# A change to a kernel

A Trainium2 kernel in raw Bass. Each change is traced through the code before it is run; then its result is given, and at the end why.

## The inputs

From the reference program:

~~~python
D_MODEL = 1024
BATCH = 1
SEQ = 256
DEPTH = 2
CHUNK = 64
Q_BLOCK = 128
NORM_EPS = 1e-6
NEG_INF = -1e30
N_EVEN = (DEPTH + 1) // 2
N_ODD = DEPTH // 2
RWKV_HEAD_DIM = 64
RWKV_WIDTH = D_MODEL // 2
RWKV_HEADS = RWKV_WIDTH // RWKV_HEAD_DIM
DECAY_LORA = 64
ICLR_LORA = 64
GATE_LORA = 160
RWKV_GN_EPS = 1e-5 * RWKV_HEAD_DIM
RWKV_SPLITS = (RWKV_WIDTH, 2 * RWKV_WIDTH, 3 * RWKV_WIDTH,
               3 * RWKV_WIDTH + DECAY_LORA, 3 * RWKV_WIDTH + DECAY_LORA + ICLR_LORA)
RWKV_COLS = 3 * RWKV_WIDTH + DECAY_LORA + ICLR_LORA + GATE_LORA
S5_WIDTH = D_MODEL - RWKV_WIDTH
S5_GROUP = 16
S5_GROUPS = S5_WIDTH // S5_GROUP
S5_STATE = 64
S5_DT_MIN = 1e-3
S5_DT_MAX = 1e-1
IN_COLS = RWKV_COLS + S5_WIDTH
MIX_WIDTH = RWKV_WIDTH + S5_WIDTH
DIFF_HEAD_DIM = 64
DIFF_V_DIM = 2 * DIFF_HEAD_DIM
DIFF_HEADS = D_MODEL // DIFF_V_DIM
DIFF_WIDTH = DIFF_HEADS * DIFF_V_DIM
MEM_LEN = 256
MEM_HEADS = 4
MEM_HEAD_DIM = D_MODEL // MEM_HEADS
D_FF = 2816
N_EXPERTS = 8
TOP_K = 2
def setup_inputs(seed=0):
    out = dict(first_inputs(seed))
    for name, value in second_inputs(seed + 1).items():
        if name != "x":
            out[name + "_2"] = value
    return out
def setup_inputs(seed=0):
    import zlib
    import numpy as np
    out = dict(_drawn_inputs(seed))
    spreads = {}
    factors = {'norm_xattn': 4.277,
     'norm_mem': 3.4,
     'xa_q_gain': 3.645,
     'xa_k_gain': 3.684,
     'rw_k_k': 7.463,
     's5_lam_re': 200.0,
     's5_b_glu': 2.719,
     'da_lam_q1': 25.817,
     'q_norm_2': 3.664,
     'conv_b_2': 5.832,
     'da_q_gain': 4.366,
     'da_k_gain': 4.727,
     'da_lam_k2': 4.632,
     'da_sub_gain': 4.121,
     'moe_b_router': 16.68}
    for name, (base, spread) in spreads.items():
        noise = np.random.default_rng([zlib.crc32(name.encode()), seed]).standard_normal(out[name].shape)
        drawn = base * np.exp(spread * noise) if base else spread * noise
        out[name] = jnp.asarray(drawn.astype(out[name].dtype))
    for name, factor in factors.items():
        out[name] = (out[name] * factor).astype(out[name].dtype)
    return out
~~~

## The kernel

This version passes the check below. Parts that the changes do not touch are left out, as marked.

~~~python
from contextlib import ExitStack
import numpy as np
import concourse.bass as bass
from concourse import mybir
F32 = mybir.dt.float32
F32R = mybir.dt.float32r
ALU = mybir.AluOpType
ACT = mybir.ActivationFunctionType
AX_X = mybir.AxisListType.X
P = 128
T = 256
TT = T // P
D = 1024
DT = D // P
EPS = 1e-6
LAMBDA_INIT = 0.8 - 0.6 * float(np.exp(-0.3))
RING = 7
CHUNK = 2048
D_FF = 2816
FT = D_FF // P
# ... lines 21 to 25 left out
SPLITS = 3
CROWD = P
LN2 = float(np.log(2.0))
LN_EXP = "natural_log_exp_and_others"
# ... lines 30 to 52 left out
    rows = [strict, upto, folded, -upto]
    half = np.arange(64)
# ... lines 55 to 58 left out
    rows.append(np.tile(np.eye(64, dtype=f), (2, 1)))
    c["chunk_masks"] = np.concatenate(rows, 1)
    half = 16
# ... lines 62 to 80 left out
        self.sem, self.base, self.total = sem, 0, 0
    def tick(self, n=1):
        self.total += n
        return n
    def at(self, n):
        return self.base + n
class Chunk:
    def __init__(self, slot, use, src, dst, pos):
        self.slot, self.use, self.src, self.dst, self.pos = slot, use, src, dst, pos
        self.release = None
def build(nc, ins, out, stop):
    with ExitStack() as ctx:
# ... lines 93 to 95 left out
        def sig(name):
            if name not in signals:
                signals[name] = Signal(ctx.enter_context(nc.semaphore(name)))
            return signals[name]
# ... lines 100 to 105 left out
        ident = sb("ident", P)
# ... lines 107 to 112 left out
        both = ctx.enter_context(nc.psum_tensor("bank01", [P, 2, 512], F32))
        bank = [both[:, 0], both[:, 1]]
# ... lines 115 to 117 left out
        EPS_COL, ZERO_COL, GN_COL, RS_COL, NLAM, ONE_COL, HALFPI = range(7)
# ... lines 119 to 138 left out
        tiles_done = sig("tiles_done")
        landed = [sig(f"landed{i}") for i in range(RING)]
        phases = [0]
        block = ctx.enter_context(nc.Block())
# ... lines 143 to 147 left out
                def _(eng):
                    eng.drain().then_inc(fence.sem, 1)
                    eng.wait_ge(fence.sem, n)
# ... lines 151 to 186 left out
        def ordered(eng, s, ins_):
            ins_.then_inc(s.sem, s.tick())
            eng.wait_ge(s.sem, s.total)
        act_own, dve_own = sig("act_own"), sig("dve_own")
        def stay_on(pe, b, count):
            for _ in range(count):
                pe.matmul(bank[b][:, 0:P], ones[:], ones[:], start=True, stop=True)
        COLS = {}
        loads = []
        at = [0]
        def vec(name, src, n, w=P, rep=1):
# ... lines 198 to 230 left out
        at[0] = 2 * P
# ... lines 232 to 236 left out
        for a, n, off, w, src in loads:
# ... lines 238 to 242 left out
        def colv(name, n=1, off=0):
            a = COLS[name] + off
            return col[:, a:a + n]
        W_AT = SCRATCH - 2 * SPLITS * CHUNK
        XP_AT = W_AT - 2 * DT * T
        OP_AT = XP_AT - 2 * DT * T
        NORM_AT = OP_AT - 5 * T - 8
# ... lines 250 to 253 left out
        x_plain = scratch[:, XP_AT:XP_AT + DT * T].rearrange("p (a b) -> p a b", a=DT)
        x_log, x_root = (scratch[:, NORM_AT + i * T:NORM_AT + (i + 1) * T] for i in range(2))
        x_col = scratch[:, NORM_AT + 2 * T:NORM_AT + 2 * T + 8]
        x_sum = scratch[:, NORM_AT + 2 * T + 8:NORM_AT + 3 * T + 8]
        x_sq = scratch[:, NORM_AT + 3 * T + 8:NORM_AT + 5 * T + 8].rearrange("p (a b) -> p a b", a=2)
        def rebase():
            for s in signals.values():
                s.base = s.total
# ... lines 262 to 278 left out
            def upper(self, act, n):
                if n >= len(self.chunks):
                    return
                c = self.chunks[n]
                act.wait_ge(landed[c.slot].sem, 16 * (c.use + 1))
                old = self.behind.get(n, n - SPLITS)
                if old >= 0 and n not in self.homes:
                    act.wait_ge(tiles_done.sem, self.done[old])
                act.activation(self.home(n)[0], ring[:, c.slot], ACT.Copy)\
                   .then_inc(self.rounded.sem, self.rounded.tick())
            def lower(self, dve, n):
                if n >= len(self.chunks):
                    return
                c = self.chunks[n]
                dve.wait_ge(self.rounded.sem, n + 1)
                hi, lo = self.home(n)
                dve.tensor_tensor(lo, ring[:, c.slot], hi.bitcast(F32), ALU.subtract)\
                   .then_inc(self.rest.sem, self.rest.tick())
                c.release = (self.rest.sem, n + 1)
            def need(self, pe, n):
                pe.wait_ge(self.rest.sem, n + 1)
        weights = Weights()
        evicted = sig("tiles_evicted")
        tile_no = [0]
# ... lines 303 to 328 left out
        def wide_rows(pe, c, half, banks, x, between=None):
# ... lines 330 to 349 left out
        def gather_squares(count=DT):
            flow["x_hi"], flow["x_lo"], flow["gathered"] = x_hi.base, x_lo.base, x_gathered.base + count - 1
            @block.gpsimd
            def _(pool):
                for n in range(1, count):
                    pool.wait_ge(x_squared.sem, x_squared.at(n + 1))
                    if n > 1:
                        pool.wait_ge(x_gathered.sem, x_gathered.at(n - 1))
                    pool.tensor_tensor(x_sum, x_sum, x_sq[:, n % 2], ALU.add).then_inc(x_gathered.sem, x_gathered.tick())
        def carry_hi(act, n, gain, plain, parts=x_parts):
            act.activation(x_plain[:, n] if plain else parts[:, 0, n], h[:, n], ACT.Copy, scale=gain(n))\
               .then_inc(x_hi.sem, x_hi.tick())
        def carry_square(act, n):
            if n >= 3:
                act.wait_ge(x_gathered.sem, x_gathered.at(n - 2))
            act.activation(x_sq[:, n % 2] if n else x_sum, h[:, n], ACT.Square).then_inc(x_squared.sem, x_squared.tick())
        def carry_lo(dve, n, gain, plain, parts=x_parts):
            if not plain:
                dve.wait_ge(x_hi.sem, x_hi.at(n + 1))
                dve.scalar_tensor_tensor(out=parts[:, 1, n], in0=h[:, n], scalar=gain(n),
                                         in1=parts[:, 0, n].bitcast(F32), op0=ALU.mult, op1=ALU.subtract)\
                   .then_inc(x_lo.sem, x_lo.tick())
# ... lines 372 to 404 left out
        def out_and_carry(c0, ready, gain, plain=False, early=None, begun=None, last_square=True):
# ... lines 406 to 436 left out
            def _(act):
                for n in range(DT):
                    act.wait_ge(evicted.sem, first + n + 1)
                    carry_hi(act, n, gain, plain)
                    carry_square(act, n)
                    if n == 0 and early is not None:
                        early(act)
                    if n % 2:
                        weights.upper(act, c0 + n // 2 + SPLITS)
# ... lines 446 to 448 left out
            def _(dve):
                for b in range(4):
                    dve.wait_ge(tiles_done.sem, made[b])
                    dve.tensor_tensor(h[:, 2 * b:2 * b + 2], banks[b][:, :].rearrange("p (a b) -> p a b", a=2),
                                      h[:, 2 * b:2 * b + 2], ALU.add).then_inc(h_new.sem, h_new.tick())
                    if b < 3 and used_up[b] is not None:
                        weights.lower(dve, used_up[b])
                    for q in range(2):
                        carry_lo(dve, 2 * b + q, gain, False)
                weights.lower(dve, used_up[3])
            @block.scalar
            def _(act):
                for b in range(4):
                    if b < 3 and used_up[b] is not None:
                        weights.upper(act, used_up[b])
                    act.wait_ge(h_new.sem, h_new.at(b + 1))
                    for q in range(2):
                        carry_hi(act, 2 * b + q, gain, False)
                    for q in range(2):
                        carry_square(act, 2 * b + q)
                weights.upper(act, used_up[3])
# ... lines 470 to 668 left out
            def _(pool):
                pool.memset(no_bias, 0.0).then_inc(cleared.sem, cleared.tick())
# ... lines 671 to 792 left out
        def up_and_down(xp, acts, c0, free, ready, after=None, wide=False, begin=None, emptied=None,
                        by_token=None, halves_from=None):
# ... lines 795 to 897 left out
        def swiglu(plan_, gain_next):
# ... lines 899 to 906 left out
            NT, HALVES = 2 * FT, 2
# ... lines 908 to 932 left out
            def _(pool):
                for i in range(0, FT, 2):
                    for j in (i, i + 1):
                        pool.wait_ge(gated.sem, gated.at(j + 1))
                        if j >= 2:
                            pool.wait_ge(multiplied.sem, multiplied.at(j - 1))
                        pool.tensor_tensor(sgr[:, j % 2], sg[:, j % 2], x_root, ALU.mult)\
                            .then_inc(widened.sem, widened.tick())
                    for j in (i, i + 1):
                        rest_of_act(pool, j, prod, acts)
# ... lines 943 to 973 left out
            def _(act):
                act.dma_start(dst, ins[name]).then_inc(s_.sem, s_.tick(16))
# ... lines 976 to 990 left out
            def _(pool):
                pool.memset(kz, 0.0).then_inc(cleared.sem, cleared.tick())
                pool.wait_ge(consts_in.sem, consts_in.at(16))
                for hd in range(DT):
                    pool.tensor_scalar(bias[:, hd], distance, -8.0 * 2.0 ** (-8.0 * (hd + 1) / DT), None, ALU.mult)\
                        .then_inc(cleared.sem, cleared.tick())
# ... lines 997 to 1141 left out
            def _(act):
                for n in range(DT):
                    act.wait_ge(arrived.sem, n // 2 + 1)
                    carry_hi(act, n, gain, False)
                    carry_square(act, n)
                weights.upper(act, first_chunk + 2)
            @block.vector
            def _(dve):
                weights.lower(dve, first_chunk + 2)
            gather_squares()
            flow["x_lo"] = carried
        def out_to_banks(c0, ready, y):
            rebase()
            made = []
# ... lines 1156 to 1171 left out
            def upper(act, b):
                weights.upper(act, c0 + b + SPLITS)
                if b == 2:
                    weights.upper(act, c0 + 3 + SPLITS)
            def lower(dve, b):
                weights.lower(dve, c0 + b + SPLITS)
                if b == 2:
                    weights.lower(dve, c0 + 3 + SPLITS)
            down_sums(made, y, upper, lower, False)
        def down_sums(made, y, upper=None, lower=None, load=True):
            rebase()
            pairs = [y[:, 2 * b:2 * b + 2] for b in range(4)]
            sums = bank[tile_no[0] % 4][:, 0:T]
# ... lines 1185 to 1198 left out
            def _(dve):
                for b in range(3):
                    if b:
                        dve.wait_ge(x_squared.sem, x_squared.at(b + 1))
                        if b > 1:
                            dve.wait_ge(x_gathered.sem, x_gathered.at(b - 1))
                        dve.tensor_tensor(pairs[0], pairs[0], pairs[b], ALU.add)\
                           .then_inc(x_gathered.sem, x_gathered.tick())
                    if lower:
                        lower(dve, b)
            @block.tensor
            def _(pe):
                pe.wait_ge(x_gathered.sem, x_gathered.at(2))
                for q in range(2):
                    pe.matmul(sums, ones[:], y[:, q], start=q == 0, stop=False)
                pe.wait_ge(x_squared.sem, x_squared.at(4))
                for q in range(2):
                    mm = pe.matmul(sums, ones[:], y[:, 6 + q], start=False, stop=q == 1)
                mm.then_inc(x_summed.sem, x_summed.tick())
                stay_on(pe, (tile_no[0] + 1) % 4, 13)
        def add_y(y, root, post, after, src=None):
            added, scaled = sig("h_added"), sig("y_scaled")
# ... lines 1221 to 1237 left out
        def add_and_carry(y, post, gain, left):
            root = x_rooted.total
            rebase()
            added = sig("h_added")
            add_y(y, root, post, lambda dve, n: carry_lo(dve, n, gain, False), down_bank)
            @block.vector
            def _(dve):
                weights.lower(dve, left)
            @block.scalar
            def _(act):
                for n in range(DT):
                    act.wait_ge(added.sem, added.at(n + 1))
                    carry_hi(act, n, gain, False)
                    carry_square(act, n)
                weights.upper(act, left)
            gather_squares()
        def add_and_begin(y, post, gain, left, x_first):
            root = x_rooted.total
            rebase()
            added = sig("h_added")
            add_y(y, root, post, lambda dve, n: carry_lo(dve, n, gain, False, x_first), down_bank)
            @block.vector
            def _(dve):
                weights.lower(dve, left + 1)
                weights.lower(dve, left + 2)
            @block.scalar
            def _(act):
                for n in range(DT):
                    act.wait_ge(added.sem, added.at(n + 1))
                    carry_hi(act, n, gain, False, x_first)
                    carry_square(act, n)
                weights.upper(act, left + 1)
                weights.upper(act, left + 2)
            gather_squares()
        def hybrid_chunks(l):
# ... lines 1273 to 1279 left out
            p_ = {"c": of(1152, 1408), "fv": weights.add(wide_chunks(w, (2336, 2726)))}
# ... lines 1281 to 1289 left out
        def hybrid(l, plan_, wide):
# ... lines 1291 to 1308 left out
            cq, ckv, sq, log = take(2, T), take(1, T), take(3, T), take(2, T)
            release(OP_AT + DT * T)
            cos, sin, swap, upto, fox, row_f = take(T), take(T), take(P), take(T), take(4), take(6)
            root, gates = take(2, T), take(4, TT, 6)
# ... lines 1313 to 1315 left out
            squared, summed, rooted, normed = sig("squared"), sig("summed"), sig("rooted"), sig("normed")
            gate_ready = sig("gate_ready")
            @block.scalar
            def _(act):
                act.dma_start(row_f, ins["b_f_2"][l:l + 1].to_broadcast([P, 6])).then_inc(consts_in.sem, consts_in.tick(16))
# ... lines 1321 to 1346 left out
            def _(pool):
                pool.wait_ge(evicted.sem, base + place["kr", 0] + 1)
                pool.memset(spread, 0.0).then_inc(cleared.sem, cleared.tick())
# ... lines 1350 to 1416 left out
            def _(act):
                root_x(act, rows=True, load=l == 0)
                weights.upper(act, used_up["cq", 1] + SPLITS)
                for kind, n in order:
                    key = (kind, n)
                    if kind in ("cq", "ckv"):
                        i = n if kind == "cq" else 2
                        act.wait_ge(evicted.sem, base + place[key] + 1)
                        act.activation(sq[:, i], cq[:, n] if kind == "cq" else ckv[:, 0], ACT.Square)\
                           .then_inc(squared.sem, squared.tick())
# ... lines 1427 to 1435 left out
                    if key == ("fv", 0):
                        act.wait_ge(summed.sem, summed.at(1))
                        for i, (b, div) in enumerate(((bank[6], 256), (bank[5], P))):
                            act.activation(log[:, i], b[:, 0:T], ACT.Ln, scale=1.0 / div, bias=misc[:, EPS_COL:EPS_COL + 1])\
                               .then_inc(act_own.sem, act_own.tick())
                        act.wait_ge(act_own.sem, act_own.total)
                        for i in range(2):
                            act.activation(root[:, i], log[:, i], ACT.Exp, scale=-0.5).then_inc(rooted.sem, rooted.tick())
# ... lines 1444 to 1449 left out
            def _(dve):
                dve.wait_ge(x_rooted.sem, x_rooted.at(1))
                for kind, n in order:
# ... lines 1453 to 1455 left out
                    if key == ("fv", 0):
                        dve.wait_ge(consts_in.sem, consts_in.total)
                        dve.wait_ge(rooted.sem, rooted.at(2))
# ... lines 1459 to 1499 left out
                    else:
                        to, slot = {"cq": (cq, n), "ckv": (ckv, 0), "kr": (mq, 4), "ak": (ak, n)}[kind]
# ... lines 1502 to 1513 left out
                    if key == ("fq", 0):
# ... lines 1515 to 1518 left out
                        for t in range(TT):
                            for c in range(2):
                                to = spread[:, t].rearrange("p j (s r x) -> p j s r x", s=2, r=2)[:, :, 1 - c, :, 0]
# ... lines 1522 to 1532 left out
            bias = memn[:, 0:6]
# ... lines 1534 to 1551 left out
        def attend_rows(pairs, last, o_rows, ready, begin):
# ... lines 1553 to 1556 left out
            turned, moved, mixed, stored, inverted = sig("turned"), sig("moved"), sig("mixed"), sig("out_copied"), sig("inverted")
# ... lines 1558 to 1569 left out
            def turn_o(pe, m):
# ... lines 1571 to 1573 left out
                for t in range(TT):
                    mm = pe.transpose(o_bank(m)[:, t * P:(t + 1) * P], o_rows[:, t, m * P:(m + 1) * P], ident[:])
                mm.then_inc(o_turned.sem, o_turned.tick())
            @block.tensor
            def _(pe):
                pe.wait_ge(*ready)
                for n in range(N + 7):
# ... lines 1581 to 1591 left out
                    if 2 <= n < N + 2:
# ... lines 1593 to 1597 left out
                        for q in range(2):
                            for kt in range(kts):
                                i = q * kts + kt
                                mm = pe.transpose(bank[4 + j % 2][:, i * P:(i + 1) * P], p[:, j % 3, q, kt * P:(kt + 1) * P],
                                                  ident[:])
                        mm.then_inc(turned.sem, turned.tick())
# ... lines 1604 to 1628 left out
            def _(dve):
                for n in range(N + 7):
# ... lines 1631 to 1636 left out
                    if n < N:
# ... lines 1638 to 1640 left out
                        for q, (_, scale, bias, _) in enumerate(pairs[n][2]):
                            nk = (pairs[n][1] + 1) * P
                            dve.tensor_tensor_reduce(out=shifted[:, n % 2, q, 0:nk], in0=scores(n, q), in1=bias, scale=-scale,
                                                     scalar=3e38, op0=ALU.add, op1=ALU.min,
                                                     accum_out=least[:, n % 4, q:q + 1]).then_inc(soft_in.sem, soft_in.tick())
# ... lines 1646 to 1655 left out
            def _(act):
                for n in range(N + 7):
# ... lines 1658 to 1661 left out
                    if 2 <= n < N + 2:
                        j = n - 2
                        nk = 2 * (pairs[j][1] + 1) * P
                        act.wait_ge(turned.sem, turned.at(j + 1))
# ... lines 1666 to 1669 left out
                    if n < N:
                        nk = (pairs[n][1] + 1) * P
                        for q in range(2):
                            act.wait_ge(soft_in.sem, soft_in.at(2 * n + q + 1))
                            if n >= 3 and q == 0:
                                act.wait_ge(turned.sem, turned.at(n - 2))
                            act.activation(p[:, n % 3, q, 0:nk], shifted[:, n % 2, q, 0:nk], ACT.Exp, bias=least[:, n % 4, q:q + 1],
# ... lines 1677 to 1679 left out
        BEGUN = 8
        def conv_ffn(l, plan_, gain, x_first):
            rebase()
            c0, start = plan_["ffn"], tile_no[0]
            end = c0 + FT + FT // 2
# ... lines 1685 to 1691 left out
            based, convolved, gelu, multiplied = (sig(n) for n in ("based", "convolved", "gelu", "multiplied"))
            scaled, normed = sig("y_scaled"), sig("normed")
            acts_hi, acts_lo = sig("acts_hi"), sig("acts_lo")
            NT = 2 * FT
            def taps(j, n):
                return colv(f"conv_{j}", 1, 2 * (n // 4) + n % 2 + FT * (n // 2 % 2))
# ... lines 1698 to 1700 left out
                if n >= 8:
                    pe.wait_ge(convolved.sem, convolved.at(n - 7))
                elif bank_of(n) == 7:
                    pe.wait_ge(x_rooted.sem, x_rooted.at(1))
            def turn_h(pe):
                pe.wait_ge(convolved.sem, convolved.at(NT))
                for t in range(TT):
                    for n in range(DT):
# ... lines 1709 to 1721 stand in the diff
            def _(act):
                root_x(act)
                weights.upper(act, c0 + SPLITS + 2)
                for n in range(NT + 2):
                    i = 2 * (n // 4) + n % 2
                    if n < NT:
                        if n < BEGUN:
                            act.wait_ge(scaled.sem, scaled.at(n + 1))
# ... lines 1730 to 1734 left out
                        act.activation(u[:, n % 4], bank[bank_of(n)][:, 0:T], ACT.Identity, scale=taps(f"w{l}2", n),
                                       bias=taps(f"b{l}", n)).then_inc(based.sem, based.tick())
                        if n == 0:
                            for k in range(DT):
                                act.wait_ge(normed.sem, normed.at(k + 1))
                                act.activation(x_parts[:, 0, k], xf[:, k % 4], ACT.Copy).then_inc(x_hi.sem, x_hi.tick())
                        if n % 4 >= 2:
                            act.wait_ge(convolved.sem, convolved.at(n - 1))
                            if i >= 2:
                                act.wait_ge(multiplied.sem, multiplied.at(i - 1))
                            act.activation(gl[:, i % 2], u[:, n % 4 - 2], ACT.Gelu_apprx_tanh)\
# ... lines 1746 to 1752 stand in the diff
                    if n >= 4 and n % 4 < 2:
# ... lines 1754 to 1760 stand in the diff
                dve.wait_ge(tiles_done.sem, marks[n])
                dve.tensor_tensor(ps, ps, x_root, ALU.mult).then_inc(scaled.sem, scaled.tick())
            def rest_of_x(dve, n):
                dve.wait_ge(x_hi.sem, x_hi.at(n + 1))
                dve.tensor_tensor(x_parts[:, 1, n], xf[:, n % 4], x_parts[:, 0, n].bitcast(F32), ALU.subtract)\
                   .then_inc(x_lo.sem, x_lo.tick())
            @block.vector
            def _(dve):
# ... lines 1769 to 1771 left out
                for n in range(NT + 1):
                    if n < NT:
                        ps = bank[bank_of(n)]
                        dve.wait_ge(based.sem, based.at(n + 1))
                        ordered(dve, dve_own, dve.scalar_tensor_tensor(
# ... lines 1777 to 1781 left out
                    if n == 0:
                        for k in range(DT + 2):
                            if k < DT:
                                if k >= 4:
                                    dve.wait_ge(x_lo.sem, x_lo.at(k - 3))
                                dve.scalar_tensor_tensor(out=xf[:, k % 4], in0=h[:, k], scalar=gain(k), in1=x_root,
# ... lines 1788 to 1791 left out
                    if 1 <= n < BEGUN - 3:
                        scale_tile(dve, n + 3)
                    if n >= 3 and (n - 3) % 4 < 2:
                        p_, q = divmod(n - 3, 4)
                        i = 2 * p_ + q
                        dve.wait_ge(gelu.sem, gelu.at(i + 1))
                        dve.wait_ge(convolved.sem, convolved.at(4 * p_ + q + 3))
                        if i >= 2:
                            dve.wait_ge(acts_lo.sem, acts_lo.at(i - 1))
                        dve.tensor_tensor(prod[:, i % 2], gl[:, i % 2], u[:, 2 + q], ALU.mult)\
# ... lines 1802 to 1817 stand in the diff
            gained = x_plain.rearrange("p a b -> p (a b)").rearrange("p (a b) -> p a b", a=2 * TT)
            rows = memn[:, :, :].rearrange("p a b -> p (a b)").rearrange("p (a b) -> p a b", a=2 * TT)
            wasted = y[:, 4:8].rearrange("p a b -> p (a b)").rearrange("p (a b) -> p a b", a=2)
            sums, eps = x_sq[:, 0, 0:4], x_sq[:, 0, 4:6]
            log, root = x_sq[:, 1, 0:2], x_sq[:, 1, 2:4]
            h_turned, gain_in = sig("turned"), sig("late_vectors_in")
            squared, based, rooted, scaled = sig("squared"), sig("floored"), sig("rooted"), sig("y_scaled")
            added, stored = sig("h_added"), sig("out_copied")
            @block.scalar
            def _(act):
                act.preload_act_table_set(LN_EXP)
                for t in range(TT):
                    for half in range(2):
                        n = 2 * t + half
                        act.wait_ge(tiles_done.sem, made[n])
                        if t:
                            act.wait_ge(squared.sem, squared.at(half + 1))
                        act.activation(wasted[:, half], bank[4 + n][:, :], ACT.Square, scale=1.0 / 32,
                                       accum_out=sums[:, n:n + 1]).then_inc(squared.sem, squared.tick())
                    act.wait_ge(squared.sem, squared.at(2 * t + 2))
                    act.wait_ge(based.sem, based.at(t + 1))
                    ordered(act, act_own, act.activation(log[:, t:t + 1], sums[:, 2 * t + 1:2 * t + 2], ACT.Ln,
                                                         bias=eps[:, t:t + 1]))
                    act.activation(root[:, t:t + 1], log[:, t:t + 1], ACT.Exp, scale=-0.5)\
                       .then_inc(rooted.sem, rooted.tick())
            @block.gpsimd
            def _(pool):
                for t in range(TT):
                    pool.wait_ge(squared.sem, squared.at(2 * t + 1))
                    pool.tensor_scalar(eps[:, t:t + 1], sums[:, 2 * t:2 * t + 1], EPS, None, ALU.add)\
                        .then_inc(based.sem, based.tick())
            @block.vector
            def _(dve):
                dve.wait_ge(gain_in.sem, gain_in.total)
                dve.wait_ge(h_turned.sem, h_turned.total)
                for t in range(TT):
                    for half in range(2):
                        n = 2 * t + half
                        dve.wait_ge(squared.sem, squared.at(n + 1))
                        dve.tensor_tensor(gained[:, n], bank[4 + n][:, :], gain[:, half], ALU.mult)\
                           .then_inc(scaled.sem, scaled.tick())
                    dve.wait_ge(rooted.sem, rooted.at(t + 1))
                    for half in range(2):
                        n = 2 * t + half
                        dve.wait_ge(scaled.sem, scaled.at(n + 1))
                        dve.scalar_tensor_tensor(out=rows[:, n], in0=gained[:, n], scalar=root[:, t:t + 1],
                                                 in1=bank[n][:, :], op0=ALU.mult, op1=ALU.add)\
                           .then_inc(added.sem, added.tick())
            def store(eng, n):
                t, half = divmod(n, 2)
                eng.wait_ge(added.sem, added.at(n + 1))
# ... lines 1869 to 1871 left out
            def _(act):
                store(act, 2)
                act.wait_ge(stored.sem, stored.at(64))
            def stores(sp):
                for n in (0, 1, 3):
                    store(sp, n)
            return stores, None
# ... lines 1879 to 1892 left out
        def plan_chunks():
            def cols(src, wide=D):
                return weights.add(col_chunks(src, range(0, wide + 1, 256)))
            p_ = {}
            p_["hy"] = cols(ins["hy_w_out"][0])
            p_["q0"] = cols(ins["xa_w_q"][0])
            p_["o0"] = cols(ins["xa_w_o"][0])
            p_["ffn"] = weights.add(ffn_chunks([(ins["ff_w_gate"][0], 0), (ins["ff_w_up"][0], 0)], ins["ff_w_down"][0]))
            p_["qkv"] = cols(ins["da_w_qkv"][0], 2 * D)
            weights.add(wide_chunks(ins["da_w_qkv"][0], (2 * D, 2 * D + 512, 3 * D)))
            p_["da_o"] = cols(ins["da_w_o"][0])
            p_["q1"] = cols(ins["xa_w_q"][1])
            p_["kv1"] = cols(ins["xa_w_kv"][1], D)
            weights.add(wide_chunks(ins["xa_w_kv"][1], (D, D + 512, 2 * D)))
            p_["o1"] = cols(ins["xa_w_o"][1])
            return p_
# ... lines 1909 to 1917 left out
        def front(y, k0, v0, mixed):
# ... lines 1919 to 1954 left out
            squared, summed, rooted, normed = sig("squared"), sig("summed"), sig("rooted"), sig("normed")
            scaled, freed, k_squared, k_summed = sig("memory_scaled"), sig("front_free"), sig("k_squared"), sig("k_summed")
            k_rooted, k_normed = sig("k_rooted"), sig("k_normed")
            spread, turned, filled = sig("s5_spread"), sig("turned"), sig("s5_filled")
# ... lines 1959 to 1973 left out
            def later_loads(sp, last):
                for i, n in enumerate(("s5_b_re", "s5_b_im")):
                    sp.dma_start(bn[:, i], ins[n][0].rearrange("(j two) p i -> (two p) j i", two=2)).then_inc(loaded.sem, 16)
                for i, n in enumerate(("s5_c_re", "s5_c_im")):
                    rows = ins[n][0].rearrange("g i p -> (g i) p").rearrange("(m q) p -> q m p", q=P)
                    for a_ in range(2):
                        sp.dma_start(cn[:, i, :, 64 * a_:64 * a_ + 64], rows).then_inc(loaded.sem, 16)
                sp.dma_start(half_ones[:], ins["c_half_ones"]).then_inc(late_in.sem, 16)
# ... lines 1982 to 1987 left out
            def _(pool):
                pool.memset(tables, 0.0).then_inc(cleared.sem, cleared.tick())
                pool.memset(ones[:], 1.0).then_inc(cleared.sem, cleared.tick())
                for c_, v_ in ((EPS_COL, EPS), (ZERO_COL, 0.0), (GN_COL, 1e-5 * 64), (RS_COL, 9 * LN2), (ONE_COL, 1.0)):
                    pool.memset(misc[:, c_:c_ + 1], v_).then_inc(cleared.sem, cleared.tick())
            @block.sync
            def _(sp):
                sp.wait_ge(cleared.sem, cleared.at(1))
                for piece in first:
                    vector_load(sp, piece, vectors_in)
                    vectors_in.tick(16)
            @block.vector
            def _(dve):
                for b in range(4):
                    dve.wait_ge(turned.sem, turned.at(b + 1))
# ... lines 2003 to 2005 left out
                dve.wait_ge(turned.sem, turned.at(5))
                dve.tensor_copy(col[:, 0:P], bank[2][:, 0:P]).then_inc(dve_own.sem, dve_own.tick())
                for n in range(DT):
                    dve.wait_ge(turned.sem, turned.at(n + 6))
# ... lines 2010 to 2013 left out
            def _(act):
                act.dma_start(mrow, ins["mem"][0].rearrange("(t p) d -> p t d", p=P)).then_inc(memory_in.sem, memory_in.tick(16))
                act.dma_start(ident[:], ins["c_ident"]).then_inc(consts_in.sem, consts_in.tick(16))
# ... lines 2017 to 2024 left out
                for t in range(TT):
                    act.activation(m_sq[:, t], mrow[:, t], ACT.Square, accum_out=stat[:, t:t + 1])\
                       .then_inc(act_own.sem, act_own.tick())
                act.wait_ge(act_own.sem, act_own.total)
                ordered(act, act_own, act.activation(stat[:, 2:4], stat[:, 0:2], ACT.Ln, scale=1.0 / D,
                                                     bias=misc[:, EPS_COL:EPS_COL + 1]))
# ... lines 2031 to 2036 left out
                act.activation(dt[64:P], ldt[64:P, 1:G:2], ACT.Exp).then_inc(ready.sem, ready.tick())
                def square(t):
                    act.wait_ge(dve_own.sem, copied[t // 2])
                    act.activation(sq[:, t], h[:, t], ACT.Square).then_inc(squared.sem, squared.tick())
                for t in range(4):
                    square(t)
                for t in range(DT):
                    act.wait_ge(dve_own.sem, copied[4 + t])
                    act.activation(memg[:, t], memn[:, t], ACT.Copy, scale=colv("norm_mem", 1, t))\
                       .then_inc(scaled.sem, scaled.tick())
# ... lines 2047 to 2049 left out
            def _(pe):
                pe.wait_ge(consts_in.sem, consts_in.at(16))
                for t, s_ in enumerate((rows_in, second_rows_in)):
                    pe.wait_ge(s_.sem, s_.at(16))
                    for n in range(DT):
                        at_ = n % 2 * T + t * P
                        mm = pe.transpose(bank[4 + n // 2][:, at_:at_ + P], xrow[:, t, n * P:(n + 1) * P], ident[:])
                        if t and n % 2:
                            mm.then_inc(turned.sem, turned.tick())
                pe.wait_ge(vectors_in.sem, vectors_in.total)
                pe.transpose(bank[2][:, 0:P], tables[:, 0], ident[:]).then_inc(turned.sem, turned.tick())
                pe.wait_ge(moved.sem, moved.at(2))
                for n in range(DT):
# ... lines 2063 to 2066 left out
                    mm.then_inc(turned.sem, turned.tick())
# ... lines 2068 to 2193 left out
            def _(pool):
                pool.memset(wide, 0.0).then_inc(zeroed.sem, zeroed.tick())
                pool.memset(ct[:, 0:2], 0.0).then_inc(zeroed.sem, zeroed.tick())
                for t in range(DT):
                    pool.wait_ge(k_rooted.sem, k_rooted.at(t // 4 + 1))
                    pool.tensor_tensor(k0[:, t], k0[:, t], krs[:, t // 2], ALU.mult).then_inc(k_normed.sem, k_normed.tick())
            @block.scalar
            def _(act):
# ... lines 2202 to 2217 left out
                def k_roots(n):
                    act.wait_ge(k_summed.sem, k_summed.at(2 * n + 2))
                    for q in range(2):
                        ordered(act, act_own, act.activation(kln[:, q], bank[2 * n][:, q * T:(q + 1) * T], ACT.Ln, scale=1.0 / 256,
                                                             bias=misc[:, EPS_COL:EPS_COL + 1]))
# ... lines 2223 to 2397 left out
        def rwkv(y, v0, mixed, late, plan_):
# ... lines 2399 to 2408 left out
            halves = lw.rearrange("p a (b t) -> p (a b) t", b=2)
# ... lines 2410 to 2416 left out
            def _(pool):
                pool.memset(resets, 1.0).then_inc(reset_in.sem, reset_in.tick())
                pool.wait_ge(reset_in.sem, reset_in.at(1))
                pool.memset(resets.rearrange("p j (c t) -> p j c t", c=CH)[:, :, :, 0:1], 0.0)\
                    .then_inc(reset_in.sem, reset_in.tick())
            squashed, raised, taken = sig("lora_squashed"), sig("lora_product"), sig("lora_taken")
            scaled, squared, summed, rooted = sig("rw_scaled"), sig("squared"), sig("summed"), sig("rooted")
            blended, floored, summed_up, cut = sig("rw_blended"), sig("floored"), sig("rw_summed"), sig("rw_cut")
            raised_e, mixed_rk, turned, copied = sig("rw_exps"), sig("rw_rk"), sig("turned"), sig("copied")
            factors, curved = sig("rw_factors"), sig("gated")
            left, cleared, centering = sig("rw_banks_left"), sig("rw_cleared"), sig("rw_centered")
# ... lines 2428 to 2984 left out
        def moe(c0, o_ready, gain, gain_next):
# ... lines 2986 to 3014 left out
            def _(pool):
                pool.wait_ge(evicted.sem, tile_no[0] + 1)
                pool.memset(wr, 0.0).then_inc(cleared.sem, cleared.tick())
# ... lines 3018 to 3070 left out
            def _(act):
                for n in range(4):
                    if n == 2:
                        root_x(act, full=False, rows=True)
                    half, t = divmod(n, 2)
                    act.wait_ge(turned.sem, turned.at(n + 1))
                    act.activation(xt_parts[0][:, t, half * 512:(half + 1) * 512], bank[(free + n) % 4][:, :], ACT.Copy)\
                       .then_inc(copied.sem, copied.tick())
                act.wait_ge(chosen.sem, chosen.at(2))
                act.activation(top[:, 3], top[:, 2], ACT.Exp).then_inc(chosen.sem, chosen.tick())
# ... lines 3081 to 3176 left out
            gated, multiplied, acts_turned, acts_hi, acts_lo, y_out, back, added = (
# ... lines 3178 to 3386 left out
            def upper(act, e, m, odd, next_=0):
                chunk_in(act, e, m, next_)
                act.activation(weight_hi[:, slot(m, odd + next_)], ring[:, m % ROUND], ACT.Copy).then_inc(weights_hi.sem, 1)
# ... lines 3390 to 3400 left out
            def pe_fast(pe):
                leaving = []
                def turn(e, i):
                    wait(pe, multiplied, e, i + 1)
                    if i == 1:
                        wait(pe, gate_out, e, 1)
                    if i >= 2:
                        wait(pe, acts_lo, e, i - 1)
                    for q in range(4):
                        mm = pe.transpose(bank[6 + i % 2][:, q * P:(q + 1) * P], prod[:, i % 2, q * P:(q + 1) * P], ident[:])
                    mm.then_inc(acts_turned.sem, 1)
                def body(e, odd, first, last):
                    pair_wait(pe, tokens_lo, e // 2, 4)
                    pair_wait(pe, fetched, e // 2, 4)
                    for b in range(NB):
# ... lines 3416 to 3433 left out
                        if b == 1:
                            if not first:
                                wait(pe, added, e, 0)
# ... lines 3437 to 3529 left out
                def lower(e, m, odd, next_=0):
                    wait(dve, weights_hi, e, m + 1 + next_ * NC)
                    at_ = slot(m, odd + next_)
                    dve.tensor_tensor(weight_lo[:, at_], ring[:, m % ROUND], weight_hi[:, at_].bitcast(F32), ALU.subtract)\
                       .then_inc(weights_lo.sem, 1)
# ... lines 3535 to 3594 left out
            def _(pe):
                stay_on(pe, 4, 4)
# ... lines 3597 to 3616 left out
            def _(act):
                act.wait_ge(turned.sem, turned.at(4))
# ... lines 3619 to 3663 left out
        k0, v0, p_ = layer0_mixer()
        ready = cross_attention(0, {"q": p_["q0"]}, (k0, v0))
        out_and_carry(p_["o0"], ready, lambda n: colv("norm_ffn", 1, n))
        swiglu(p_, lambda n: colv("norm_mix", 1, DT + n))
        begun, ready = diff_mixer(p_)
        out_and_carry(p_["da_o"], ready, lambda n: colv("norm_xattn", 1, DT + n), begun=begun)
        ready = cross_attention(1, {"q": p_["q1"], "k": p_["kv1"], "v": p_["kv1"] + 4})
        plans = moe(p_["o1"], ready, lambda n: colv("norm_ffn", 1, DT + n), lambda n: colv("ln_mix_pre_2", 1, n))
        enter(lambda n: colv("ln_mix_pre_2", 1, n), plans[0]["c"])
        for l, p_ in enumerate(plans):
            ready = hybrid(l, p_, True)
            y = scratch[:, 0:DT * T].rearrange("p (a b) -> p a b", a=DT)
            x_first = parts_at(3 * CHUNK, f"x_first{l}", 2, DT, T)
            left = p_["o"] + 3 + SPLITS
            places = [parts_at(a, f"home{l}{n}", CHUNK)[:, :] for n, a in enumerate((CHUNK, 2 * CHUNK, OP_AT, 0))]
            weights.homes.update({left: (places[0], places[1]), left + 1: (places[2], places[3])})
            weights.turned.append(left + 2)
            weights.behind.update({left + 2: left - SPLITS, left + 3: left - 2, left + 4: left - 1})
# ... lines 3682 to 3690 stand in the diff
            for c in plan:
                if callable(c):
                    c(sp, last)
                    continue
                if last[c.slot][0] is not None:
# ... lines 3696 to 3702 stand in the diff
da_lam_k1 da_lam_q2 da_lam_k2 da_sub_gain da_w_o moe_w_router moe_b_router moe_w_gate moe_w_up moe_w_down rel_bias_2
ln_mix_pre_2 ln_mix_post_2 ln_ffn_pre_2 ln_ffn_post_2 w_in_2 b_f_2 q_norm_2 kv_norm_2 w_uq_2 w_ukv_2 w_o_2 w_up_2
conv_w_2 conv_b_2 w_down_2""".split()
STOP = None
def kernel(**inputs):
    import concourse.bacc as bacc
    from concourse.bass_utils import run_bass_kernel_spmd
    nc = bacc.Bacc("TRN2", target_bir_lowering=False, num_devices=1)
# ... lines 3711 to 3721 left out
~~~

## The check

Each version is built for the chip and then run in the instruction-level simulator with its race detector on. The run must end, and the outputs must be finite and agree with the reference within bounds. A version can fail by a data race, a semaphore race, a deadlock, NaN or inf, wrong values, a read of memory that it has not written, or a refusal by the build. The simulator fills memory that was never written with NaN and refuses most reads of bytes that still belong to an earlier tile.

## Change 1, to the kernel above

~~~diff
--- before.py
+++ after.py
@@ -1709,13 +1709,13 @@
                         mm = pe.transpose(bank[2 * t + n // 4][:, n % 4 * P:(n % 4 + 1) * P], h[:, n, t * P:(t + 1) * P],
                                           ident[:])
                 mm.then_inc(h_turned.sem, h_turned.tick())
-            by_token = l == 1
+            closing = l == 1
             h_turned, gain_in = sig("turned"), sig("late_vectors_in")
             marks, made = up_and_down(x_parts, acts, c0, free, x_ready(), sum_x, True,
                                       {"x": x_first, "tiles": BEGUN, "bank": bank_of,
                                        "ready": lambda k: (x_lo.sem, x_lo.at(k + 1))},
                                       lambda pe: pe.wait_ge(convolved.sem, convolved.at(NT - 4)),
-                                      turn_h if by_token else None)
+                                      turn_h if closing else lambda pe: None)
             def chunk_after(n):
                 return c0 + n // 2 + SPLITS + 1 if n % 2 and 5 <= n < NT - 1 else None
             @block.scalar
@@ -1746,7 +1746,7 @@
                                .then_inc(gelu.sem, gelu.tick())
                     if n == 4:
                         act.wait_ge(tiles_done.sem, marks[BEGUN - 1])
-                    if n == BEGUN + 2 and by_token:
+                    if n == BEGUN + 2 and closing:
                         act.dma_start(y[:, 0:4].rearrange("p a b -> p (a b)"),
                                       ins["ln_ffn_post_2"][l:l + 1].to_broadcast([P, D]))\
                            .then_inc(gain_in.sem, gain_in.tick(16))
@@ -1754,7 +1754,7 @@
                         round_act(act, i - 2, prod, acts)
                     if n < NT and chunk_after(n) is not None:
                         weights.upper(act, chunk_after(n))
-                for c in range(c0 + FT + SPLITS, end if by_token else end + 2):
+                for c in range(c0 + FT + SPLITS, end if closing else end + 2):
                     weights.upper(act, c)
             def scale_tile(dve, n):
                 ps = bank[bank_of(n)][:, 0:T]
@@ -1802,16 +1802,86 @@
                            .then_inc(multiplied.sem, multiplied.tick())
                     if n < NT and chunk_after(n) is not None:
                         weights.lower(dve, chunk_after(n))
-                for c in range(c0 + FT + SPLITS, end if by_token else end + 2):
+                for c in range(c0 + FT + SPLITS, end if closing else end + 2):
                     weights.lower(dve, c)
             @block.gpsimd
             def _(pool):
                 for i in range(FT):
                     rest_of_act(pool, i, prod, acts)
-            if by_token:
+            if closing:
                 return finish_rows(made, y)
-            down_sums(made, y)
-            return y, end + 2
+            return made, y, end + 2
+        def turn_and_carry(made, y, post, gain, left):
+            rebase()
+            rows = y[:, :, :].rearrange("p a b -> p (a b)").rearrange("p (t d) -> p t d", t=TT)
+            wasted = x_plain.rearrange("p a b -> p (a b)").rearrange("p (a b) -> p a b", a=2 * TT)
+            sums, eps = x_sq[:, 0, 0:4], x_sq[:, 0, 4:6]
+            log, root = x_sq[:, 1, 0:2], x_sq[:, 1, 2:4]
+            squared, based, rooted, scaled = sig("squared"), sig("floored"), sig("rooted"), sig("y_scaled")
+            rows_turned, added = sig("turned"), sig("h_added")
+            halves = [(t, half) for t in range(TT) for half in range(2)]
+            def turned_to(n):
+                return bank[4 + n // 2][:, n % 2 * T:(n % 2 + 1) * T] if n < 4 else bank[n - 4][:, T:2 * T]
+            def scale_rows_on(n):
+                return rows[:, n // 2, n % 2 * 512:n % 2 * 512 + 512], bank[4 + n][:, :], root[:, n // 2:n // 2 + 1]
+            scaled_by_act = sig("scaled")
+            @block.scalar
+            def _(act):
+                act.preload_act_table_set(LN_EXP)
+                for t in range(TT):
+                    for half in range(2):
+                        n = 2 * t + half
+                        act.wait_ge(tiles_done.sem, made[n])
+                        act.activation(wasted[:, n], bank[4 + n][:, :], ACT.Square, scale=1.0 / 32,
+                                       accum_out=sums[:, n:n + 1]).then_inc(squared.sem, squared.tick())
+                    act.wait_ge(squared.sem, squared.at(2 * t + 2))
+                    act.wait_ge(based.sem, based.at(t + 1))
+                    ordered(act, act_own, act.activation(log[:, t:t + 1], sums[:, 2 * t + 1:2 * t + 2], ACT.Ln,
+                                                         bias=eps[:, t:t + 1]))
+                    act.activation(root[:, t:t + 1], log[:, t:t + 1], ACT.Exp, scale=-0.5)\
+                       .then_inc(rooted.sem, rooted.tick())
+                act.wait_ge(rooted.sem, rooted.at(TT))
+                to, src, r = scale_rows_on(3)
+                act.activation(to, src, ACT.Copy, scale=r).then_inc(scaled_by_act.sem, scaled_by_act.tick())
+                for n in range(DT):
+                    act.wait_ge(added.sem, added.at(n + 1))
+                    carry_hi(act, n, gain, False)
+                    carry_square(act, n)
+                weights.upper(act, left)
+            @block.gpsimd
+            def _(pool):
+                for t in range(TT):
+                    pool.wait_ge(squared.sem, squared.at(2 * t + 1))
+                    pool.tensor_scalar(eps[:, t:t + 1], sums[:, 2 * t:2 * t + 1], EPS, None, ALU.add)\
+                        .then_inc(based.sem, based.tick())
+            @block.tensor
+            def _(pe):
+                for t in range(TT):
+                    for n in range(DT):
+                        if t and n >= 4:
+                            pe.wait_ge(scaled_by_act.sem, scaled_by_act.at(1))
+                        else:
+                            pe.wait_ge(scaled.sem, scaled.at(3 if t else 2))
+                        mm = pe.transpose(turned_to(n)[:, t * P:(t + 1) * P], rows[:, t, n * P:(n + 1) * P], ident[:])
+                        if t:
+                            mm.then_inc(rows_turned.sem, rows_turned.tick())
+                    if t == 0:
+                        stay_on(pe, (tile_no[0] + 1) % 4, 6)
+            @block.vector
+            def _(dve):
+                for n in range(3):
+                    dve.wait_ge(rooted.sem, rooted.at(n // 2 + 1))
+                    to, src, r = scale_rows_on(n)
+                    dve.tensor_scalar(to, src, r, None, ALU.mult).then_inc(scaled.sem, scaled.tick())
+                for n in range(DT + 1):
+                    if n < DT:
+                        dve.wait_ge(rows_turned.sem, rows_turned.at(n + 1))
+                        dve.scalar_tensor_tensor(out=h[:, n], in0=turned_to(n), scalar=post(n), in1=h[:, n], op0=ALU.mult,
+                                                 op1=ALU.add).then_inc(added.sem, added.tick())
+                    if n:
+                        carry_lo(dve, n - 1, gain, False)
+                weights.lower(dve, left)
+            gather_squares()
         def finish_rows(made, y):
             rebase()
             gain = y[:, 0:4].rearrange("p a b -> p (a b)").rearrange("p (a b) -> p a b", a=2)
@@ -3682,9 +3752,11 @@
             gain = lambda n, l=l: colv("ln_ffn_pre_2", 1, l * DT + n)
             out_to_banks(p_["o"], ready, y)
             add_and_begin(y, lambda n: colv("ln_mix_post_2", 1, l * DT + n), gain, left, x_first)
-            y, left = conv_ffn(l, p_, gain, x_first)
+            ended = conv_ffn(l, p_, gain, x_first)
             if l == 0:
-                add_and_carry(y, lambda n: colv("ln_ffn_post_2", 1, n), lambda n: colv("ln_mix_pre_2", 1, DT + n), left)
+                turn_and_carry(ended[0], ended[1], lambda n: colv("ln_ffn_post_2", 1, n),
+                               lambda n: colv("ln_mix_pre_2", 1, DT + n), ended[2])
+        stores = ended[0]
         @block.sync
         def _(sp):
             last = [(None, None)] * RING
@@ -3696,7 +3768,7 @@
                     sp.wait_ge(*last[c.slot])
                 sp.dma_start(c.dst, c.src).then_inc(landed[c.slot].sem, 16)
                 last[c.slot] = c.release
-            y(sp)
+            stores(sp)
 NAMES = """x mem norm_mix norm_xattn norm_mem norm_ffn xa_w_q xa_w_kv xa_q_gain xa_k_gain xa_w_o hy_w_in rw_mu rw_w0
 rw_w_up rw_a0 rw_a_up rw_g_up rw_k_k rw_k_a rw_r_k rw_ln_w rw_ln_b s5_lam_re s5_lam_im s5_log_dt s5_b_re s5_b_im
 s5_c_re s5_c_im s5_d s5_w_glu s5_b_glu hy_w_out ff_w_gate ff_w_up ff_w_down da_w_qkv da_q_gain da_k_gain da_lam_q1
~~~

### Trace

1. The diff, hunk by hunk.
   - `by_token` becomes `closing`. For l=0 the last argument of `up_and_down` changes from `None` to `lambda pe: None`, so layer 0's down product is also formed by token, in banks 4 to 7.
   - The dma guard and the two chunk loops are only renamed.
   - `down_sums(made, y)` goes for l=0, and `made, y, end + 2` is returned.
   - New `turn_and_carry`: touches `y` as rows, `x_plain` as `wasted`, `x_sq` for statistics, banks 0 to 7, and semaphores `squared`, `floored`, `rooted`, `y_scaled`, `scaled`, `turned`, `h_added`, `x_hi`, `x_lo`.
   - The caller takes `ended`, and `stores = ended[0]`.

2. Return values. For l=0 `ended` is (made, y, end+2), and all three are used. For l=1 `finish_rows` returns `stores, None`, so `ended[0]` is the function called by `stores(sp)`. The names resolve.

3. Does forming layer 0's down product by token without `turn_h` lack a needed wait? `turn_h` waits for `convolved.at(NT)`, NT=44, before writing banks 0 to 3. The new code first writes these banks in the t=0 transposes, n=4..7, after `scaled.at(2)`. Those scalings wait for `rooted.at(1)`, which follows `made[0]` and `made[1]`. A finished down row needs all 22 activations, and the last of these come from `convolved` tiles. All 44 tiles have therefore been read. This closes.

4. Statistics. n=0: ACT squares bank 4 with scale 1/32, so the sum is divided by 1024. Pool adds EPS to column 0 and increments `floored`. n=1: bank 5 gives column 1. ACT waits for `squared.at(2)` and `based.at(1)`, then forms Ln of column 1 with bias eps, and `ordered` waits before Exp. t=1 has columns 2, 3 and waits at 4 and 2. The values are right, and `sums`, `eps`, `log`, `root` occupy separate columns.

5. Are `root` columns overwritten too early? `carry_square(1)` writes all of `x_sq[:, 1]`. DVE's three reads precede `scaled.at(3)`, then `rows_turned`, then `added`, on which ACT waits. ACT's own read, in the scaling of n=3, comes earlier on ACT, whose queue the Trainium skill's TensorE page calls strict FIFO. `carry_square(2)` overwrites `x_sq[:, 0]`, whose Pool read ended with `based.at(2)`. Closed for these.

6. `wasted` and `x_parts`. Four squares fill 4×512 = 2048 columns, each its own. ACT passes `squared.at(4)` before any `carry_hi`. `finish_rows` writes this region at the same stage, after the up matmuls that read `x_parts`. The `made[0]` wait puts the up tiles behind it here too.

7. Rows. n=0: `rows[:, 0, 0:512]` from bank 4; n=1: `rows[:, 0, 512:1024]` from bank 5; n=2: `rows[:, 1, 0:512]` from bank 6, all on DVE. n=3: bank 7 on ACT. PE t=0 waits for 2 scalings, t=1 n<4 for 3, and t=1 n>=4 for `scaled_by_act`. Each transposed [128,128] block has a finished source. FP32 SBUF input, FP32 PSUM output and a [P,1] scalar are legal.

8. Targets. `turned_to(0)` is bank 4 columns 0:256, `turned_to(1)` bank 4 columns 256:512, `turned_to(2)` and `(3)` bank 5 in the same way, and n=4..7 are banks 0..3 columns 256:512. Banks 4 and 5 were read by `scaled.at(2)` before the t=0 writes. DVE's n=2 reads bank 6 and ACT's n=3 reads bank 7, neither of which PE writes here.

9. Are DVE's reads of the transposed tiles kept off PE's bank? PE at t=1:
   - n=0 writes bank 4 columns 128:256, and `mm.then_inc(rows_turned.sem, ...)` raises the count to 1.
   - n=1 has only `pe.wait_ge(scaled.sem, scaled.at(3))`, already met, and at once writes bank 4 columns 384:512.
   DVE n=0 waits for `rows_turned.at(1)` and reads bank 4 columns 0:256, all 128 partitions. Nothing orders PE's n=1 write against this read. The same holds for n=2 and n=3 in bank 5. The Trainium skill's PSUM page says that a TensorE write and a VectorE read in one bank and quadrant at once collide even at disjoint columns. The front's row transposes increment only `if t and n % 2`, once a whole bank is filled; here the count rises after half a bank.

10. A middle and a last trip. n=4: PE writes bank 0, count 5, then n=5 writes bank 1; DVE reads bank 0 alone. n=7 ends with bank 3. No collision among these. `stay_on` writes columns 0:128 of one of banks 0 to 3 between t=0 and t=1, before any reader, and leaves the 256:384 data in place.

11. What follows on PE? The next hybrid's tiles can start once early `x_lo` values exist, while DVE still has banks 0 to 3 to read for n=4..7. The guard for the first tile is in left-out lines, so this stays open.

12. Carry. For each n DVE adds into `h`, increments `added`, and ACT then writes `x_hi` and the square. `carry_lo(n-1)` waits for `x_hi.at(n)`. DVE n+1 needs `rows_turned` and, behind `carry_lo(n-1)`, `x_hi.at(n)`, which follows earlier adds, so there is no cycle. It reads `h[:, n-1]`, whose write was signalled through `added` and ACT's `x_hi`, so the read-after-write on DVE is covered.

13. Weighing. Arithmetic, statistics, rows and waits hold together, so finite right values and an end to the run are expected. The fault met first is step 9: PE's t=1 n=1 transpose and DVE's n=0 read share bank 4 with no ordering, and PE has no wait to hold it back. Step 11 is only possible. The forecast is a PSUM bank conflict, reported as a data race.

Verdict before the run: it fails with a data race (chance of passing: 32 in 100).

### Result

The version failed with a data race.

~~~text
PsumBankConflict: PSUM bank conflict (core 0): DVE READ(bank4) and the earlier PE WRITE(bank4) both use PSUM bank 4, partitions 0-31, and nothing orders them: the earlier instruction is PE instruction #11405 and engine DVE is only synchronized with PE instructions through #11404.
Prior Instruction I-22334 :  PE Matmult wait:S[y_scaled]>=19 out=[dt.float32@bank4_set+384:[[512, 128], [1, 128]]] in=[dt.float32@ident_set:[[128, 128], [1, 128]], dt.float32@scratch_set+14272:[[33600, 128], [1, 128]]] start_tensor_calc=True stop_tensor_calc=True is_transpose=True tile_size=(128, 128) tile_position=(0, 0)  update:S[turned]++1
Current Instruction I-22356 : DVE TensorScalarPtr wait:S[turned]>=78 out=[dt.float32@h_set:[[2048, 128], [1, 256]]] in=[dt.float32@bank4_set:[[512, 128], [1, 256]], dt.float32@col_set+176:[[640, 128], [1, 1]], dt.float32@h_set:[[2048, 128], [1, 256]]] op0=AluOpType.mult reverse0=False op1=AluOpType.add reverse1=False apply_transpose=False is_tensor_scalar_addr=False is_scalar_tensor_tensor=True is_tensor_tensor_scan=False negate_second_output=False  update:S[h_added]++1
~~~

## Trying a fix

Step 9 names this fault: PE #11405 writes bank 4 from column 384, the t=1, n=1 transpose, while DVE's n=0 read waits only for `turned` 78, met by #11404. Bank 5 repeats it. Step 11's likely reuse of banks 0 to 3 needs an order too.

~~~diff
--- before.py
+++ after.py
@@ -1868,4 +1868,5 @@
                     if t == 0:
                         stay_on(pe, (tile_no[0] + 1) % 4, 6)
+                pe.wait_ge(added.sem, added.at(DT))
             @block.vector
             def _(dve):
@@ -1876,5 +1877,5 @@
                 for n in range(DT + 1):
                     if n < DT:
-                        dve.wait_ge(rows_turned.sem, rows_turned.at(n + 1))
+                        dve.wait_ge(rows_turned.sem, rows_turned.at(n // 2 * 2 + 2 if n < 4 else n + 1))
                         dve.scalar_tensor_tensor(out=h[:, n], in0=turned_to(n), scalar=post(n), in1=h[:, n], op0=ALU.mult,
                                                  op1=ALU.add).then_inc(added.sem, added.tick())
~~~

DVE now waits for counts 2, 2, 4, 4, 5, 6, 7, 8, so both transposes of bank 4 or 5 end before its read. PE's closing wait for `added.at(DT)` keeps later tiles off banks still being read. It makes no cycle: the adds need only finished transposes, ACT's carries and Pool's sums. What remains is a hidden conflict with left-out lines of the next hybrid or over the memory of `y`, so a pass is likely but not sure. Chance of passing: 77 in 100.

The patched version failed with a data race.

~~~text
RaceCondition: Single-core race (core 0)
WRITE(scratch) without proper synchronization with prior op READ(scratch) which is Activation instruction #1434, but this WRITE is only synchronized with Activation instructions through #1433.
Prior Instruction I-22268 : ACT Activation wait:S[rooted]>=37 out=[dt.float32@scratch_set+14656:[[33600, 128], [1, 512]]] in=[dt.float32@bank7_set:[[512, 128], [1, 512]], 0, dt.float32@scratch_set+12867:[[33600, 128], [1, 1]], 0] func=ActivationFunctionType.Copy  update:S[scaled]++1
Current Instruction I-22274 : ACT Activation out=[dt.float32@scratch_set+12864:[[33600, 128], [1, 256]]] in=[dt.float32@h_set+256:[[2048, 128], [1, 256]], 0, 1, 0] func=ActivationFunctionType.Square  update:S[x_squared]++1
~~~

### A second try, on top of the first

The bank 4 fault no longer shows; the first patch leaves this race on ACT alone. ACT #1434 is the n=3 scaling: it reads bank 7 and `root[:, 1:2]`, column 12867, and raises `scaled`. I-22274 is `carry_square(1)`, which writes all 256 columns of `x_sq[:, 1]` from 12864. Its wait for `added.at(2)` leads back to PE's first two t=1 transposes. These wait for `scaled.at(3)`, DVE's count; only n>=4 waits for `scaled_by_act`, ACT's. Queue order, on which step 5 relied, does not prove the read finished. The change's `act.activation(to, src, ACT.Copy, scale=r)` lacks a completion wait. `ordered` supplies it before every carry. A wait on PE would hold back transposes that do not need n=3.

~~~diff
--- before.py
+++ after.py
@@ -1843,5 +1843,5 @@
                 act.wait_ge(rooted.sem, rooted.at(TT))
                 to, src, r = scale_rows_on(3)
-                act.activation(to, src, ACT.Copy, scale=r).then_inc(scaled_by_act.sem, scaled_by_act.tick())
+                ordered(act, scaled_by_act, act.activation(to, src, ACT.Copy, scale=r))
                 for n in range(DT):
                     act.wait_ge(added.sem, added.at(n + 1))
~~~

`ordered` raises `scaled_by_act` by the same 1 and makes ACT wait for it, so 12867 has been read before `carry_square(1)`. PE's `scaled_by_act.at(1)` keeps its value. The scaling depends only on finished `root` and bank 7, so no cycle arises. ACT's other reads of `x_sq` are waited for through `act_own` and `rooted`. A conflict in the next hybrid's left-out lines could still show, which keeps the odds short of certain. Chance of passing: 80 in 100.

The patched version passed the check.

The run confirms that the two patches together pass; the patched version was not run on a chip. `ordered` cures the second fault by making ACT wait for its own read, a pause before its carries. The paired counts serve bank 5 too and delay DVE's reads for n=0 and n=2. PE's wait for `added.at(DT)` was never tested alone, rests on step 11's doubt about left-out lines, and gives up any earlier start of PE's next tiles.

## Why change 1 failed

The PSUM rule is in the first message and on the Trainium skill's PSUM page. The page measures that a TensorE write and a VectorE read in one bank and quadrant, overlapping in time, raise `PSUM_COLLISION`, even at disjoint columns, and that colliding readers mostly get wrong data. A count raised after each tile orders that tile's columns; the bank is ordered only if the reader's count follows the last write into it, or if the next write waits for the read. A chip is exposed too.

The second rule comes from the check: between two compute instructions of one engine too, as here on ScalarE, a write over bytes that the earlier instruction reads and the later one does not needs a wait or an explicit drain that covers that read's completion. A wait through other engines serves only if its chain includes the completion of that instruction or of a later compute instruction or drain on the same engine. No run shows whether a chip would let this write overtake the read; the second failure is the check's alone.

Before the change, layer 0 had neither pattern. `add_and_carry` followed `down_sums`, with no transposes read back tile by tile, and took its root through `x_rooted`. `finish_rows` does keep `root` in `x_sq`, but no `carry_square` follows it there.

The failing kernel on a chip: not run.

The trace in hindsight. Step 9 decided the first failure and names the exact pair; it also names bank 5, for n=2 and n=3, which the run did not reach. Step 5 is right about DVE's reads of `root`, but it closed ACT's own read by queue order, and the check refused exactly that once the bank fault was gone. The strict FIFO statement that it cites stands on the TensorE page, and it gives the order of the queue; the check asks for a wait on the read's completion. So step 13, "Arithmetic, statistics, rows and waits hold together", went too far on the waits. The pass bears out its expectation of right values, in the patched version. Step 11 rested on left-out lines and stays unsettled, because the patched version holds PE back until all eight adds are done.

To carry over. When one engine writes several tiles into one PSUM bank and another reads them tile by tile in the same quadrants, check that the count the reader waits for comes after the last write into that bank, or that each later write waits for the read; an order on the columns alone is not enough. When a small result lives in a buffer that is soon reused, check that each reader's completion is waited for, the writing engine's own reads included.
